# Spreading the layer-0 modulation projection around the filter MLP, with a new home for its row buffer and for the zero source of the slot table

A Trainium2 kernel in raw Bass, reviewed for correctness before it was run.

## The reference

~~~python
import math
import jax
import jax.numpy as jnp
from jax import lax
import numpy as np
D_MODEL = 1024
BATCH = 1
SEQ = 128
DEPTH = 2
DEC_BATCH = 1
DEC_SEQ = 256
PAST_LEN = 128
GRID_W = 64
N_MIXERS = 2
N_HYENA_LAYERS = (DEPTH + 1) // 2
N_ATTN_LAYERS = DEPTH // 2
SHORT_CONV = 3
FILTER_HIDDEN = 64
N_BANDS = 16
POS_EMB_DIM = 1 + 2 * N_BANDS
DECAY_TARGET = 1e-2
FAST_DECAY_PCT = 0.3
SLOW_DECAY_PCT = 1.5
N_HEADS = 16
HEAD_DIM = D_MODEL // N_HEADS
WIN_ROWS = 8
WIN_COLS = 16
Q_BLOCK = 128
N_GROUPS = 4
EXPERTS_PER_GROUP = 4
N_EXPERTS = N_GROUPS * EXPERTS_PER_GROUP
TOP_K = 2
D_EXPERT = 512
DEEPNORM_ALPHA = (2 * DEPTH) ** 0.25
DEEPNORM_BETA = (8 * DEPTH) ** -0.25
LN_EPS = 1e-5
kernel_name = 'hybrid_hyena_natten_hmoe_diffusion_step'
def _layer_norm(x, g, b):
    xf = x.astype(jnp.float32)
    mu = jnp.mean(xf, axis=-1, keepdims=True)
    var = jnp.mean(jnp.square(xf - mu), axis=-1, keepdims=True)
    y = (xf - mu) * lax.rsqrt(var + LN_EPS) * g.astype(jnp.float32) + b.astype(jnp.float32)
    return y.astype(x.dtype)
def _adaln(cond, w, b):
    mod = jax.nn.silu(cond) @ w + b
    return [m[:, None, :] for m in jnp.split(mod, 6, axis=-1)]
def _modulate(x, shift, scale):
    return x * (1 + scale) + shift
def _short_conv(x, w, b):
    L = x.shape[1]
    pad = SHORT_CONV // 2
    xp = jnp.pad(x, ((0, 0), (pad, SHORT_CONV - 1 - pad), (0, 0)))
    y = b
    for j in range(SHORT_CONV):
        y = y + xp[:, j:j + L] * w[j]
    return y
def _hyena_filter(L, f_w1, f_b1, f_w2, f_b2, f_w3, f_freq, decay):
    pos = jnp.arange(L, dtype=jnp.float32)[:, None]
    t = pos / max(L - 1, 1)
    bands = jnp.linspace(1e-4, N_BANDS - 1, N_BANDS, dtype=jnp.float32)
    ang = (2.0 * math.pi / L) * pos * bands
    feat = jnp.concatenate([t, jnp.cos(ang), -jnp.sin(ang)], axis=-1)
    h = jnp.sin(f_freq * (feat @ f_w1 + f_b1))
    h = jnp.sin(f_freq * (h @ f_w2 + f_b2))
    h = (h @ f_w3).astype(jnp.float32) * jnp.exp(-t * jnp.abs(decay).astype(jnp.float32))
    return h[:, :D_MODEL], h[:, D_MODEL:]
def _bidir_long_conv(u, h_fwd, h_bwd):
    L = u.shape[1]
    n = 2 * L
    k = jnp.concatenate([h_fwd, jnp.zeros((1, D_MODEL), jnp.float32), h_bwd[1:][::-1]], axis=0)
    k_f = jnp.fft.rfft(k, n=n, axis=0)
    u_f = jnp.fft.rfft(u.astype(jnp.float32), n=n, axis=1)
    return jnp.fft.irfft(u_f * k_f[None], n=n, axis=1)[:, :L]
def _hyena(x, w_in, b_in, conv_w, conv_b, f_w1, f_b1, f_w2, f_b2, f_w3, f_freq, decay, d_skip, w_out, b_out):
    L = x.shape[1]
    z = _short_conv(x @ w_in + b_in, conv_w, conv_b)
    x0, x1, v = jnp.split(z, 3, axis=-1)
    h_fwd, h_bwd = _hyena_filter(L, f_w1, f_b1, f_w2, f_b2, f_w3, f_freq, decay)
    u = (v * x1).astype(jnp.float32)
    y = (_bidir_long_conv(u, h_fwd, h_bwd) + u * d_skip.astype(jnp.float32)) * x0.astype(jnp.float32)
    return y.astype(x.dtype) @ w_out + b_out
def _qkv(x, w, b):
    B, L, _ = x.shape
    q, k, v = jnp.split(x @ w + b, 3, axis=-1)
    split = lambda t: t.reshape(B, L, N_HEADS, HEAD_DIM).transpose(0, 2, 1, 3)
    return split(q), split(k), split(v)
def _merge_heads(t):
    B, H, L, Dh = t.shape
    return t.transpose(0, 2, 1, 3).reshape(B, L, H * Dh)
def _context_attention(q, k, v):
    B, H, L, Dh = q.shape
    nb = L // Q_BLOCK
    scale = HEAD_DIM ** -0.5
    qb = q.reshape(B, H, nb, Q_BLOCK, Dh).transpose(2, 0, 1, 3, 4)
    def block(qi):
        s = jnp.einsum('bhqd,bhkd->bhqk', qi, k).astype(jnp.float32) * scale
        p = jax.nn.softmax(s, axis=-1).astype(v.dtype)
        return jnp.einsum('bhqk,bhkd->bhqd', p, v)
    o = lax.map(block, qb)
    return o.transpose(1, 2, 0, 3, 4).reshape(B, H, L, Dh)
def _neighbourhood_attention(q, k, v, k_ctx, v_ctx, rpb):
    B, H, L, Dh = q.shape
    rows = L // GRID_W
    kh = min(WIN_ROWS, rows)
    kw = WIN_COLS
    scale = HEAD_DIM ** -0.5
    r = jnp.arange(rows)
    row_start = jnp.clip(r - kh // 2, 0, rows - kh)
    row_idx = row_start[:, None] + jnp.arange(kh)[None, :]
    col = jnp.arange(GRID_W)
    col_start = jnp.clip(col - kw // 2, 0, GRID_W - kw)
    in_band = (col[None, :] >= col_start[:, None]) & (col[None, :] < col_start[:, None] + kw)
    dr_idx = row_idx - r[:, None] + (WIN_ROWS - 1)
    dc_idx = jnp.clip(col[None, :] - col[:, None], -(kw - 1), kw - 1) + (WIN_COLS - 1)
    bias = rpb[:, dr_idx[:, None, :, None], dc_idx[None, :, None, :]].astype(jnp.float32)
    bias = jnp.where(in_band[None, None, :, None, :], bias, -jnp.inf)
    def one_request(args):
        qi, ki, vi, kci, vci = args
        qg = qi.reshape(H, rows, GRID_W, Dh)
        kr = ki.reshape(H, rows, GRID_W, Dh)[:, row_idx]
        vr = vi.reshape(H, rows, GRID_W, Dh)[:, row_idx]
        s_loc = jnp.einsum('hrqd,hrkwd->hrqkw', qg, kr).astype(jnp.float32) * scale + bias
        s_ctx = jnp.einsum('hrqd,hcd->hrqc', qg, kci).astype(jnp.float32) * scale
        m = jnp.maximum(jnp.max(s_loc, axis=(-2, -1)), jnp.max(s_ctx, axis=-1))
        e_loc = jnp.exp(s_loc - m[..., None, None])
        e_ctx = jnp.exp(s_ctx - m[..., None])
        denom = jnp.sum(e_loc, axis=(-2, -1)) + jnp.sum(e_ctx, axis=-1)
        p_loc = (e_loc / denom[..., None, None]).astype(vi.dtype)
        p_ctx = (e_ctx / denom[..., None]).astype(vi.dtype)
        o = jnp.einsum('hrqkw,hrkwd->hrqd', p_loc, vr) + jnp.einsum('hrqc,hcd->hrqd', p_ctx, vci)
        return o.reshape(H, L, Dh)
    return lax.map(one_request, (q, k, v, k_ctx, v_ctx))
def _hier_moe(x, w_group, b_group, w_expert, b_expert, w_up, w_down):
    B, L, D = x.shape
    t = x.reshape(B * L, D)
    g_logits = (t @ w_group + b_group).astype(jnp.float32)
    g_prob = jax.nn.softmax(g_logits, axis=-1)
    g_sel = jnp.argmax(g_logits, axis=-1)
    g_w = jnp.take_along_axis(g_prob, g_sel[:, None], axis=-1)
    e_logits = (t @ w_expert + b_expert).astype(jnp.float32).reshape(-1, N_GROUPS, EXPERTS_PER_GROUP)
    e_logits = jnp.take_along_axis(e_logits, g_sel[:, None, None], axis=1)[:, 0]
    e_prob = jax.nn.softmax(e_logits, axis=-1)
    top_w, top_i = lax.top_k(e_prob, TOP_K)
    top_w = top_w / jnp.sum(top_w, axis=-1, keepdims=True)
    expert_id = g_sel[:, None] * EXPERTS_PER_GROUP + top_i
    combine = jnp.sum(jax.nn.one_hot(expert_id, N_EXPERTS, dtype=jnp.float32) * (g_w * top_w)[..., None], axis=1)
    combine = combine.astype(x.dtype)
    y = jnp.zeros_like(t)
    for e in range(N_EXPERTS):
        a, b = jnp.split(t @ w_up[e], 2, axis=-1)
        y = y + combine[:, e:e + 1] * ((jax.nn.silu(a) * b) @ w_down[e])
    return y.reshape(B, L, D)
def _normal(key, shape, scale):
    return jax.random.normal(key, shape, jnp.float32) * scale
def setup_inputs(seed: int = 0) -> dict:
    key = jax.random.key(seed)
    ks = jax.random.split(key, 40)
    D = D_MODEL
    nh, na = N_HYENA_LAYERS, N_ATTN_LAYERS
    min_decay = math.log(DECAY_TARGET) / SLOW_DECAY_PCT
    max_decay = math.log(DECAY_TARGET) / FAST_DECAY_PCT
    decay0 = jnp.tile(jnp.linspace(min_decay, max_decay, D, dtype=jnp.float32), 2)
    return {
        'x_prompt': _normal(ks[0], (BATCH, SEQ, D), 1.0),
        'x_sample': _normal(ks[1], (DEC_BATCH, DEC_SEQ, D), 1.0),
        'cache_k': _normal(ks[2], (DEC_BATCH, na, N_HEADS, PAST_LEN, HEAD_DIM), 1.0),
        'cache_v': _normal(ks[3], (DEC_BATCH, na, N_HEADS, PAST_LEN, HEAD_DIM), 1.0),
        'c': _normal(ks[4], (DEC_BATCH, D), 1.0),
        'c_ctx': _normal(ks[5], (D,), 1.0),
        'w_ada': _normal(ks[6], (DEPTH, D, 6 * D), 0.5 * D ** -0.5),
        'b_ada': _normal(ks[7], (DEPTH, 6 * D), 0.02),
        'ln_g': 1.0 + _normal(ks[8], (DEPTH, 2, D), 0.02),
        'ln_b': _normal(ks[9], (DEPTH, 2, D), 0.02),
        'hy_w_in': _normal(ks[10], (nh, D, 3 * D), D ** -0.5),
        'hy_b_in': _normal(ks[11], (nh, 3 * D), 0.02),
        'hy_conv_w': _normal(ks[12], (nh, SHORT_CONV, 3 * D), SHORT_CONV ** -0.5),
        'hy_conv_b': _normal(ks[13], (nh, 3 * D), 0.02),
        'hy_f_w1': _normal(ks[14], (nh, POS_EMB_DIM, FILTER_HIDDEN), POS_EMB_DIM ** -0.5),
        'hy_f_b1': _normal(ks[15], (nh, FILTER_HIDDEN), 0.02),
        'hy_f_w2': _normal(ks[16], (nh, FILTER_HIDDEN, FILTER_HIDDEN), FILTER_HIDDEN ** -0.5),
        'hy_f_b2': _normal(ks[17], (nh, FILTER_HIDDEN), 0.02),
        'hy_f_w3': _normal(ks[18], (nh, FILTER_HIDDEN, 2 * D), 0.1 * FILTER_HIDDEN ** -0.5),
        'hy_f_freq': 1.0 + _normal(ks[19], (nh, FILTER_HIDDEN), 0.02),
        'hy_decay': decay0[None] + _normal(ks[20], (nh, 2 * D), 0.1),
        'hy_d': _normal(ks[21], (nh, D), 0.1),
        'hy_w_out': _normal(ks[22], (nh, D, D), DEEPNORM_BETA * D ** -0.5),
        'hy_b_out': _normal(ks[23], (nh, D), 0.02),
        'na_w_qkv': _normal(ks[24], (na, D, 3 * D), D ** -0.5),
        'na_b_qkv': _normal(ks[25], (na, 3 * D), 0.02),
        'na_rpb': _normal(ks[26], (na, N_HEADS, 2 * WIN_ROWS - 1, 2 * WIN_COLS - 1), 0.02),
        'na_w_out': _normal(ks[27], (na, D, D), DEEPNORM_BETA * D ** -0.5),
        'na_b_out': _normal(ks[28], (na, D), 0.02),
        'moe_w_group': _normal(ks[29], (DEPTH, D, N_GROUPS), D ** -0.5),
        'moe_b_group': _normal(ks[30], (DEPTH, N_GROUPS), 0.01),
        'moe_w_expert': _normal(ks[31], (DEPTH, D, N_EXPERTS), D ** -0.5),
        'moe_b_expert': _normal(ks[32], (DEPTH, N_EXPERTS), 0.01),
        'moe_w_up': _normal(ks[33], (DEPTH, N_EXPERTS, D, 2 * D_EXPERT), D ** -0.5),
        'moe_w_down': _normal(ks[34], (DEPTH, N_EXPERTS, D_EXPERT, D), DEEPNORM_BETA * D_EXPERT ** -0.5),
    }
def reference(x_prompt, x_sample, cache_k, cache_v, c, c_ctx, w_ada, b_ada, ln_g, ln_b,
              hy_w_in, hy_b_in, hy_conv_w, hy_conv_b, hy_f_w1, hy_f_b1, hy_f_w2, hy_f_b2, hy_f_w3,
              hy_f_freq, hy_decay, hy_d, hy_w_out, hy_b_out,
              na_w_qkv, na_b_qkv, na_rpb, na_w_out, na_b_out,
              moe_w_group, moe_b_group, moe_w_expert, moe_b_expert, moe_w_up, moe_w_down):
    yp = x_prompt
    ys = x_sample
    cond_ctx = c_ctx[None, :]
    new_k_layers = []
    new_v_layers = []
    for i in range(DEPTH):
        j = i // N_MIXERS
        sm_p, cm_p, gm_p, sf_p, cf_p, gf_p = _adaln(cond_ctx, w_ada[i], b_ada[i])
        sm_s, cm_s, gm_s, sf_s, cf_s, gf_s = _adaln(c, w_ada[i], b_ada[i])
        hp = _modulate(yp, sm_p, cm_p)
        hs = _modulate(ys, sm_s, cm_s)
        if i % N_MIXERS == 0:
            hy = (hy_w_in[j], hy_b_in[j], hy_conv_w[j], hy_conv_b[j], hy_f_w1[j], hy_f_b1[j], hy_f_w2[j],
                  hy_f_b2[j], hy_f_w3[j], hy_f_freq[j], hy_decay[j], hy_d[j], hy_w_out[j], hy_b_out[j])
            op = _hyena(hp, *hy)
            os_ = _hyena(hs, *hy)
        else:
            qp, kp, vp = _qkv(hp, na_w_qkv[j], na_b_qkv[j])
            op = _merge_heads(_context_attention(qp, kp, vp)) @ na_w_out[j] + na_b_out[j]
            new_k_layers.append(kp)
            new_v_layers.append(vp)
            qs, ks_, vs = _qkv(hs, na_w_qkv[j], na_b_qkv[j])
            att = _neighbourhood_attention(qs, ks_, vs, cache_k[:, j], cache_v[:, j], na_rpb[j])
            os_ = _merge_heads(att) @ na_w_out[j] + na_b_out[j]
        yp = _layer_norm(DEEPNORM_ALPHA * yp + gm_p * op, ln_g[i, 0], ln_b[i, 0])
        ys = _layer_norm(DEEPNORM_ALPHA * ys + gm_s * os_, ln_g[i, 0], ln_b[i, 0])
        moe = (moe_w_group[i], moe_b_group[i], moe_w_expert[i], moe_b_expert[i], moe_w_up[i], moe_w_down[i])
        fp = _hier_moe(_modulate(yp, sf_p, cf_p), *moe)
        fs = _hier_moe(_modulate(ys, sf_s, cf_s), *moe)
        yp = _layer_norm(DEEPNORM_ALPHA * yp + gf_p * fp, ln_g[i, 1], ln_b[i, 1])
        ys = _layer_norm(DEEPNORM_ALPHA * ys + gf_s * fs, ln_g[i, 1], ln_b[i, 1])
    new_k = jnp.stack(new_k_layers, axis=1)
    new_v = jnp.stack(new_v_layers, axis=1)
    return (yp, ys, new_k, new_v)
_drawn_inputs = setup_inputs
def setup_inputs(seed=0):
    import zlib
    import numpy as np
    out = dict(_drawn_inputs(seed))
    spreads = {}
    factors = {'cache_k': 6.262,
     'cache_v': 5.239,
     'hy_b_in': 23.334,
     'hy_conv_b': 23.684,
     'hy_f_b1': 8.0,
     'hy_f_b2': 8.0,
     'hy_f_freq': 25.355,
     'hy_decay': 21.646,
     'hy_d': 4.04,
     'hy_b_out': 8.0,
     'na_b_qkv': 3.008,
     'na_rpb': 64.0,
     'na_b_out': 8.0,
     'moe_b_group': 64.0,
     'moe_b_expert': 62.745}
    for name, (base, spread) in spreads.items():
        noise = np.random.default_rng([zlib.crc32(name.encode()), seed]).standard_normal(out[name].shape)
        drawn = base * np.exp(spread * noise) if base else spread * noise
        out[name] = jnp.asarray(drawn.astype(out[name].dtype))
    for name, factor in factors.items():
        out[name] = (out[name] * factor).astype(out[name].dtype)
    return out
~~~

## The kernel before

This version passed the check below.

Parts that the change does not touch are left out, as marked.

~~~python
import math
from contextlib import ExitStack
import numpy as np
import concourse.bass as bass
from concourse import mybir
D = 1024
KT = D // 128
PROMPT, SAMPLE = 128, 256
TOK = PROMPT + SAMPLE
TT = TOK // 128
COND = [0, 1, 1]
DEPTH = 2
HEADS, DH = 16, 64
PAST = 128
GRID_W, ROWS, WIN_ROWS, WIN_COLS = 64, SAMPLE // 64, 8, 16
RPB_C = 2 * WIN_COLS - 1
RPB_H = (2 * WIN_ROWS - 1) * RPB_C
RPB_WIN = 5 * RPB_C + GRID_W
EXPERTS, GROUPS, PER_GROUP = 16, 4, 4
FE = 512
SLOT_TOK = 128
MAX_NB = TOK // SLOT_TOK
MAX_BLOCKS = 2 * TOK // SLOT_TOK + EXPERTS
FH, FEAT = 64, 33
ALPHA = (2 * DEPTH) ** 0.25
LN_EPS = 1e-5
PAD = TOK + 3
SEQ_AT = [(0, PROMPT, 1), (PROMPT, TOK, PROMPT + 2)]
TILE_AT = [1, PROMPT + 2, PROMPT + 2 + 128]
NEG = -1.0e30
RING = 6
ADA_EARLY = 6
ADA_W, IN_W, OUT_W, QKV_W = 12, 6, 2, 6
MOE_W = 3 * EXPERTS
W_AT, W_N = {}, {}
_at = 0
for _name, _n in [("ada0", ADA_W), ("in", IN_W), ("out0", OUT_W), ("ada1", ADA_EARLY), ("moe0", MOE_W),
                  ("ada1late", ADA_W - ADA_EARLY), ("qkv", QKV_W), ("out1", OUT_W), ("moe1", MOE_W)]:
    W_AT[_name], W_N[_name] = _at, _n
    _at += _n
G_AT = {}
_at = 0
for _name, _n in [("vec", 2), ("ada0", 24), ("mlp", 2), ("filt", 12), ("filtK", 12), ("gm0", 4), ("xm0", 8),
                  ("in", 24), ("ut", 6), ("dft", 12), ("inv", 8), ("out0", 6), ("ada1a", 4), ("gf0", 4), ("xf0", 8),
                  ("logit0", 1), ("ada1b", 4), ("rank0", 1), ("tok0", 6), ("ada1c", 4), ("ada1d", 12),
                  ("gm1", 4), ("xm1", 8), ("qk", 16), ("v", 6), ("kout", 2), ("kctx", 2),
                  ("ot", 8), ("out1", 6), ("gf1", 4), ("xf1", 8), ("logit1", 1), ("rank1", 1), ("tok1", 6)]:
    G_AT[_name] = _at
    _at += _n
ADA_SEG = {0: [("ada0", 0, 12)], 1: [("ada1a", 0, 2), ("ada1b", 2, 2), ("ada1c", 4, 2), ("ada1d", ADA_EARLY, 6)]}
def ada_piece(l, n):
    return W_AT["ada1late"] + n - ADA_EARLY if l == 1 and n >= ADA_EARLY else W_AT[f"ada{l}"] + n
def ada_row(n):
    return 0 if n == 0 else 2 * n - 1
def ada_col(n, count):
    return min(2 * n + 2, 2 * count - 1)
V_ADA, V_CC, V_CS, V_BQK = 0, 96, 104, 112
V_BIN, V_CW, V_CB = 128, 152, 224
DFT_COLS = 2560
MC_TRI, MC_ONES, MC_BEFORE, MC_THR = 0, 128, 256, 512
MC_PREF = MC_THR + MAX_NB
MC_COLS = MC_PREF + 4
def shape_constants():
# ... lines 64 to 89 left out
    band = np.tile(np.where(band, 0.0, NEG), (2, 1)).astype(np.float32)
# ... lines 91 to 98 left out
def build(nc, A, y_prompt, y_sample, new_k, new_v):
    f32, i32 = mybir.dt.float32, mybir.dt.int32
    ACT = mybir.ActivationFunctionType
    ALU = mybir.AluOpType
    AX = mybir.AxisListType.X
    ctx = ExitStack()
    with ctx:
# ... lines 106 to 108 left out
        RA = RING * 16384
        RX0 = RA + 12288 + 12384
        RTOK = RX0 + 12384
        RK = RTOK + 12288
        RM = RK + 24576
        RS = RM + 15872
# ... lines 115 to 125 left out
        Y = at("Y", [128, 3, 2, D], RA)
# ... lines 127 to 144 left out
        K = at("K", [128, 3, 2, D], RK)
# ... lines 146 to 153 left out
        P = at("P", [128, 3, 384], RM + 8192)
        PT = at("PT", [128, 2, 384], RM + 12800)
# ... lines 156 to 170 left out
        R = at("R", [128, 64], RM + 2112)
# ... lines 172 to 175 left out
        idxf = at("idxf", [128, 2, TT], RM + 4096)
        idx = at("idx", [128, 2, TT], RM + 4128, i32)
        pos = at("pos", [128, TT, 16], RM + 4160)
        wk = at("wk", [128, 2, TT], RM + 4352)
        xg = at("xg", [128, KT, SLOT_TOK], RM + 5888)
        sa = at("sa", [128, 4, SLOT_TOK], RM + 9984)
        he = at("he", [128, 4, SLOT_TOK], RM + 12032)
        xraw = at("xraw", [SLOT_TOK, D], RK + 12288)
        ysb = at("ysb", [SLOT_TOK, D], RK + 16384)
        arow = [at("arow", [2, 2, 512], RA + 12288), at("arow_late", [2, 2, 512], RX0)]
        o = RS
        x = at("x", [128, TT, D], o); o += 12288
        gate = at("gate", [128, 2, D], o); o += 8192
        ident = at("ident", [128, 128], o); o += 512
        VT = at("VT", [128, 248], o); o += 992
        mod = [at(f"mod{l}", [128, 48, 2], o + 384 * l) for l in range(2)]; o += 768
        scond = at("scond", [128, KT, 2], o); o += 64
        cols = at("cols", [128, 8], o); o += 32
        band = at("band", [128, GRID_W], o); o += 256
# ... lines 195 to 203 left out
        ps = [ctx.enter_context(nc.psum_tensor(f"bank{i}", [128, 512], f32)) for i in range(8)]
        slots = nc.dram_tensor("slots", [(MAX_BLOCKS + 2) * SLOT_TOK, D], f32).ap()
        def sem(name):
            return ctx.enter_context(nc.semaphore(name))
# ... lines 208 to 239 left out
        def wait_group(eng, g):
            eng.wait_ge(group_ready, g + 1)
        def wait_evacuated(eng, g):
            eng.wait_ge(evacuated[g % 8], g // 8 + 1)
# ... lines 244 to 247 left out
        def _(sp):
# ... lines 249 to 262 left out
            def wait_slot_free(i):
# ... lines 264 to 266 left out
                for l in range(DEPTH):
                    m = W_AT[f"moe{l}"]
                    if m <= j < m + MOE_W:
                        sp.wait_ge(expert_done[l], (j - m) // 3 + 1)
                        return
                sp.wait_ge(group_ready, last_group(j) + 1)
            def load(i, src, k):
                wait_slot_free(i)
                sp.dma_start(w_view(i, k, 4096 // k), src.rearrange("(k p) n -> p k n", p=128)
                             ).then_inc(w_loaded[i % RING], 16)
            def experts(l):
# ... lines 278 to 284 left out
                        free(c)
                        src = (up[bass.ds(e, 1), :, c * FE:(c + 1) * FE] if c < 2 else down[bass.ds(e, 1), :, :])
                        piece(i0 + c, src, 8 if c < 2 else 4, 512 if c < 2 else 1024, None)
                for e in range(2):
                    expert(e, first + 3 * e, lambda c, e=e: wait_slot_free(first + 3 * e + c))
                with sp.Fori(1, EXPERTS // 2) as p:
                    for half in range(2):
                        expert(2 * p + half, first + 3 * half,
                               lambda c, half=half: sp.wait_ge(expert_done[l], 2 * p + half - 1) if c == 0 else None)
            sp.wait_ge(first_in, 128)
            for s in range(ADA_W):
                load(W_AT["ada0"] + s, A["w_ada"][0][:, s * 512:(s + 1) * 512], 8)
            for s in range(IN_W):
                load(W_AT["in"] + s, A["hy_w_in"][0][:, s * 512:(s + 1) * 512], 8)
            for s in range(OUT_W):
                load(W_AT["out0"] + s, A["hy_w_out"][0][:, s * 512:(s + 1) * 512], 8)
            for s in range(ADA_EARLY):
                load(ada_piece(1, s), A["w_ada"][1][:, s * 512:(s + 1) * 512], 8)
            experts(0)
            for s in range(ADA_EARLY, ADA_W):
                if s == ADA_EARLY + 4:
                    sp.wait_ge(moe_sems[0]["rows_back2_"], 32)
                load(ada_piece(1, s), A["w_ada"][1][:, s * 512:(s + 1) * 512], 8)
            for s in range(QKV_W):
# ... lines 309 to 312 left out
            for t in range(TT):
                sp.wait_ge(ln_done, 3 * TT + t + 1)
                dst = y_prompt[0] if t == 0 else y_sample[0, (t - 1) * 128:t * 128, :]
                sp.dma_start(dst, x[:, t, :]).then_inc(y_out, 16)
            sp.wait_ge(y_out, 48)
        @block.gpsimd
        def _(pool):
            def row_to_all(dst, src, n):
                return pool.dma_start(dst, bass.AP(src.tensor, src.offset, [[0, 128], [1, n]]))
            pool.dma_start(feat[:], A["k_feat"]).then_inc(filt_in, 16)
            pool.dma_start(fw1[:], A["hy_f_w1"][0]).then_inc(filt_in, 16)
            pool.dma_start(fw2[:], A["hy_f_w2"][0]).then_inc(filt_in, 16)
            pool.dma_start(fw3[:], A["hy_f_w3"][0]).then_inc(filt_in, 16)
            pool.dma_start(cols[:], A["k_cols"]).then_inc(filt_in, 16)
            for i, n in enumerate(("hy_f_b1", "hy_f_b2", "hy_f_freq")):
                pool.dma_start(fcol[:, i:i + 1], A[n].rearrange("a (p o) -> p (a o)", o=1)).then_inc(filt_in, 16)
            row_to_all(dabs[:], A["hy_decay"], 2 * D).then_inc(filt_in, 16)
            pool.dma_start(dft[:], A["k_dft"]).then_inc(dft_in, 16)
            pool.dma_start(band[:], A["k_band"]).then_inc(dft_in, 16)
            pool.dma_start(tmp[0:1, :, :].rearrange("p a n -> p (a n)"), A["hy_d"]).then_inc(dft_in, 16)
            nc.gpsimd.memset(gate[:, 0, :], 0.0).then_inc(zero_ready, 1)
            pool.wait_ge(zero_ready, 1)
            pool.wait_ge(mod_ready, 1)
            pool.dma_start(slots.rearrange("(a p) d -> p a d", p=128),
                           gate[:, 0, :].unsqueeze(1).to_broadcast([128, (MAX_BLOCKS + 2) * SLOT_TOK // 128, D])
                           ).then_inc(zeros_out, 16)
            def load_rows(l, which, bias):
                if bias is not None:
                    row_to_all(rows[:, 0, :], bias, D).then_inc(rows_in, 16)
                row_to_all(rows[:, 1, :], A["ln_g"][l, which], D).then_inc(rows_in, 16)
                row_to_all(rows[:, 2, :], A["ln_b"][l, which], D).then_inc(rows_in, 16)
            def moe_side(l):
                S = moe_sems[l]
                pool.wait_ge(ln_done, TT * (2 * l + 1))
                pool.dma_start(wr[:, :, 0:4], A["moe_w_group"][l].rearrange("(k p) n -> p k n", p=128)).then_inc(moe_in, 16)
# ... lines 348 to 351 left out
                load_rows(l, 1, None)
                pool.wait_ge(zeros_out, 16)
                wait_all_evacuated(pool, G_AT[f"tok{l}"] + 6)
                pool.wait_ge(idx_ready, l + 1)
# ... lines 356 to 360 left out
                pool.wait_ge(S["slots_filled"], 96)
                pool.dma_start(xraw[:], slots[0:SLOT_TOK, :]).then_inc(S["xraw0_in"], 16)
                pool.wait_ge(all_stored, l + 1)
                for t in range(TT):
# ... lines 365 to 372 left out
            for i in range(2):
                src = A["na_rpb_rev"]
                first = RPB_H - (WIN_ROWS - 3) * RPB_C - WIN_COLS - (RPB_WIN - 1) + i * RPB_C
                pool.dma_start(rpb[i * GRID_W:(i + 1) * GRID_W, :, :],
                               bass.AP(src.tensor, first, [[1, GRID_W], [RPB_H, HEADS], [1, RPB_WIN]])).then_inc(att_in, 16)
            pool.dma_start(kraw[:].rearrange("t (h d) -> t h d", d=DH),
                           A["cache_k"][0, 0].rearrange("h t d -> t h d")).then_inc(att_in, 16)
# ... lines 380 to 384 left out
            for n in range(2 * HEADS):
# ... lines 386 to 389 left out
                nc.gpsimd.tensor_tensor(
                    bm[:, n % 4, :].rearrange("p (r c) -> p r c", c=GRID_W),
                    bass.AP(win.tensor, win.offset, [list(win.ap[0]), [-RPB_C, ROWS], [-1, GRID_W]]),
                    band[:].unsqueeze(1).to_broadcast([128, ROWS, GRID_W]), ALU.add).then_inc(bm_ready, 1)
            pool.wait_ge(o_evac, 6)
            pool.wait_ge(kv_out, 32)
# ... lines 396 to 398 left out
        def _(pe):
            def bank(g):
                if g >= 8:
                    wait_evacuated(pe, g - 8)
                return ps[g % 8]
            def mm(out, lhsT, rhs, first=True, last=True):
                return nc.tensor.matmul(out, lhsT, rhs, start=first, stop=last)
            def ada(l, seg):
                name, first, count = ADA_SEG[l][seg]
                for n in range(count + 1):
                    if n < count:
# ... lines 410 to 412 left out
                        w = w_view(i, 8, 512)
                        for k in range(KT):
                            last = mm(out[0:2, :], scond[:, k, :], w[:, k, :], k == 0, k == KT - 1)
                        last.then_inc(group_ready, 1)
                    if n >= 1:
                        out = bank(G_AT[name] + ada_col(n - 1, count))
                        wait_evacuated(pe, G_AT[name] + ada_row(n - 1))
                        for f in range(4):
                            last = nc.tensor.transpose(out[:, 2 * f:2 * f + 2],
                                                       arow[seg // 3][:, (first + n - 1) % 2, f * 128:(f + 1) * 128],
                                                       ident[0:2, 0:2])
                        last.then_inc(group_ready, 1)
            def gates(name, l, first_col):
                for c in range(2):
                    for h in range(2):
                        g = G_AT[name] + 2 * c + h
                        out = bank(g)
                        for j in range(4):
                            col = mod[l][:, first_col + 4 * h + j, c:c + 1]
                            last = mm(out[:, j * 128:(j + 1) * 128], col.to_broadcast([128, 128]), ident[:])
                        last.then_inc(group_ready, 1)
            def transpose_tiles(name, src, count):
                for j in range(count):
                    out = bank(G_AT[name] + j)
                    for t in range(TT):
                        last = nc.tensor.transpose(out[:, t * 128:(t + 1) * 128], src[:, t, j * 128:(j + 1) * 128], ident[:])
                    last.then_inc(group_ready, 1)
            def to_tokens(name, src):
                for t in range(TT):
                    for h in range(2):
                        out = bank(G_AT[name] + 2 * t + h)
                        for j in range(4):
                            last = nc.tensor.transpose(out[:, j * 128:(j + 1) * 128], src(4 * h + j, t), ident[:])
                        last.then_inc(group_ready, 1)
            pe.wait_ge(first_in, 128)
            out = bank(0)
            nc.tensor.transpose(out[:, 0:128], V1[:], ident[:]).then_inc(group_ready, 1)
            out = bank(1)
            nc.tensor.transpose(out[:, 0:120], V2[0:120, :], ident[0:120, 0:120]).then_inc(group_ready, 1)
            pe.wait_ge(scond_ready, 1)
            ada(0, 0)
            pe.wait_ge(filt_in, 144)
            mm(bank(G_AT["mlp"])[0:FH, 0:TOK], fw1[:], feat[:]).then_inc(group_ready, 1)
            pe.wait_ge(mh_ready, 1)
            mm(bank(G_AT["mlp"] + 1)[0:FH, 0:TOK], fw2[:], mh1[:]).then_inc(group_ready, 1)
            pe.wait_ge(mh_ready, 2)
            for t in range(TT):
                for h in range(2):
                    for d in range(2):
                        mm(bank(G_AT["filt"] + 4 * t + 2 * h + d)[:, :], mh2[:, t * 128:(t + 1) * 128],
                           fw3[:, d * D + h * 512:d * D + (h + 1) * 512]).then_inc(group_ready, 1)
            Cs = dft[:, 0:512].rearrange("p (k f) -> p k f", k=2)
            Ss = dft[:, 512:1024].rearrange("p (k f) -> p k f", k=2)
            Ci = dft[:, 1024:1536].rearrange("p (k f) -> p k f", k=2)
            Si = dft[:, 1536:2048].rearrange("p (k f) -> p k f", k=2)
            Cp, Sp, Cpi, Spi = (dft[:, 2048 + 128 * q:2176 + 128 * q] for q in range(4))
            def spectrum(name, cos_src, sin_src):
                for q in range(3):
                    for h in range(2):
                        for r in range(2):
                            out = bank(G_AT[name] + 4 * q + 2 * h + r)
# ... lines 474 to 477 left out
                            else:
                                for k in range(2):
                                    last = mm(out[:, :], (Cs, Ss)[r][:, k, (q - 1) * 128:q * 128], src[:, 1 + k, cs],
                                              k == 0, k == 1)
                            last.then_inc(group_ready, 1)
            pe.wait_ge(dft_in, 48)
            pe.wait_ge(taps_ready, 1)
            spectrum("filtK", hsum, hdif)
            pe.wait_ge(mod_ready, 1)
            gates("gm0", 0, 16)
            pe.wait_ge(x_in, 32)
            transpose_tiles("xm0", x, KT)
            wait_all_evacuated(pe, G_AT["in"])
            for s in range(IN_W):
# ... lines 492 to 494 left out
                for f in range(4):
                    out = bank(G_AT["in"] + 4 * s + f)
                    for k in range(KT):
                        last = mm(out[:, 0:TOK], w[:, k, f * 128:(f + 1) * 128], hT[:, k, :], k == 0, k == KT - 1)
                    last.then_inc(group_ready, 1)
            pe.wait_ge(u_ready, 1)
            to_tokens("ut", lambda j, t: uT[:, j, TILE_AT[t]:TILE_AT[t] + 128])
# ... lines 502 to 504 left out
            for j in range(KT):
# ... lines 506 to 510 left out
                for q in range(2):
                    for r in range(2):
                        last = mm(out[:, 128:TOK], Y[:, 1 + q, r, js], (Ci, Si)[r][:, q, :], n == 0, n == 3)
                        n += 1
                last.then_inc(group_ready, 1)
            wait_all_evacuated(pe, G_AT["out0"])
            def project_out(l, src):
                for t in range(TT):
                    for h in range(OUT_W):
# ... lines 520 to 523 left out
                        for k in range(KT):
                            last = mm(out[:, :], src[:, k, t * 128:(t + 1) * 128], w[:, k, :], k == 0, k == KT - 1)
                        last.then_inc(group_ready, 1)
            def moe(l):
                S = moe_sems[l]
# ... lines 529 to 536 left out
                for t in range(TT):
                    for k in range(KT):
                        last = mm(out[:, 20 * t:20 * t + 20], hT[:, k, t * 128:(t + 1) * 128], wr[:, k, :], k == 0, k == KT - 1)
                last.then_inc(group_ready, 1)
                if l == 0:
                    ada(1, 1)
# ... lines 543 to 549 left out
                for u in range(TT):
                    last = mm(out[:, 48:64], ones, Msel[:, u, :], u == 0, u == TT - 1)
                last.then_inc(group_ready, 1)
                to_tokens(f"tok{l}", lambda j, t: hT[:, j, t * 128:(t + 1) * 128])
                if l == 0:
                    ada(1, 2)
                wait_all_evacuated(pe, G_AT["ada1c"] + 4 if l == 0 else G_AT["tok1"] + 6)
                pe.wait_ge(nb_ready, l + 1)
                first = W_AT[f"moe{l}"]
# ... lines 559 to 563 left out
                pe.wait_ge(S["xraw0_in"], 16)
                flip_block()
                with pe.Fori(0, EXPERTS // 2) as p:
                    for half in range(2):
                        i0 = first + 3 * half
                        nb = pe.value_load(NBi[0:1, bass.ds(2 * p + half, 1)], min_val=1, max_val=MAX_NB)
                        base = pe.value_load(NBi[0:1, bass.ds(2 * p + half + 16, 1)], min_val=0, max_val=MAX_BLOCKS)
                        for c in range(3):
                            pe.wait_ge(w_loaded[(i0 + c) % RING], 16 * p + 16 * ((i0 + c) // RING + 1))
                            mm(ps[7][:, 0:2], ident[:], ident[:, 0:2])
                        wa, wb, wd = w_view(i0, 8, 512), w_view(i0 + 1, 8, 512), w_view(i0 + 2, 4, 1024)
                        with pe.Fori(0, nb) as b:
                            w1 = base + b + 1
                            pe.wait_ge(S["xg_ready"], w1 * 2)
                            for out, w, name in ((ps[1], wa, "a_ready"), (ps[2], wb, "b_ready")):
                                for f in range(4):
                                    for k in range(KT):
                                        last = mm(out[:, f * SLOT_TOK:(f + 1) * SLOT_TOK], w[:, k, f * 128:(f + 1) * 128],
                                                  xg[:, k, :], k == 0, k == KT - 1)
                                last.then_inc(S[name], 1)
                            pe.wait_ge(S["xraw_in"], w1 * 16)
                            flip_block()
                            pe.wait_ge(S["he_ready"], w1)
                            for h in range(2):
                                for k in range(4):
                                    last = mm(ps[3 + h][0:SLOT_TOK, :], he[:, k, :], wd[:, k, h * 512:(h + 1) * 512],
                                              k == 0, k == 3)
                                last.then_inc(S[f"y{h}_ready"], 1)
                        mm(ps[7][:, 0:2], ident[:], ident[:, 0:2]).then_inc(expert_done[l], 1)
                pe.wait_ge(blocks_done, 2 * l + 2)
            project_out(0, yT)
            moe(0)
            ada(1, 3)
            pe.wait_ge(mod_ready, 2)
            gates("gm1", 1, 16)
            pe.wait_ge(ln_done, TT * 2)
            transpose_tiles("xm1", x, KT)
            wait_all_evacuated(pe, G_AT["qk"])
            for s in range(4):
# ... lines 603 to 605 left out
                for f in range(4):
                    out = bank(G_AT["qk"] + 4 * s + f)
                    for k in range(KT):
                        last = mm(out[:, 0:TOK], w[:, k, f * 128:(f + 1) * 128], hT[:, k, :], k == 0, k == KT - 1)
                    last.then_inc(group_ready, 1)
            for h in range(2):
                i = W_AT["qkv"] + 4 + h
                wait_weights(pe, i)
                w = w_view(i, 8, 512)
                for t in range(TT):
                    out = bank(G_AT["v"] + TT * h + t)
                    for k in range(KT):
                        last = mm(out[:, :], hT[:, k, t * 128:(t + 1) * 128], w[:, k, :], k == 0, k == KT - 1)
                    last.then_inc(group_ready, 1)
            pe.wait_ge(att_in, 80)
            for h in range(2):
                out = bank(G_AT["kout"] + h)
                for j in range(4):
                    last = nc.tensor.transpose(out[:, j * 128:(j + 1) * 128], kraw[:, (4 * h + j) * 128:(4 * h + j + 1) * 128], ident[:])
                last.then_inc(group_ready, 1)
            for h in range(2):
                out = bank(G_AT["kctx"] + h)
                for j in range(4):
                    last = nc.tensor.transpose(out[:, j * 128:(j + 1) * 128], kT[:, 4 * h + j, 0:128], ident[:])
                last.then_inc(group_ready, 1)
            wait_all_evacuated(pe, G_AT["ot"])
            units = TT * HEADS
# ... lines 633 to 679 left out
        def _(act):
            act.dma_start(V1[0:96, :], A["b_ada"].rearrange("l (f p) -> (l f) p", p=128)).then_inc(first_in, 16)
            act.dma_start(V1[96:104, :], A["c_ctx"].rearrange("(f p) -> f p", p=128)).then_inc(first_in, 16)
            act.dma_start(V1[104:112, :], A["c"].rearrange("a (f p) -> (a f) p", p=128)).then_inc(first_in, 16)
            act.dma_start(V1[112:128, :], A["na_b_qkv"][:, 0:2 * D].rearrange("a (f p) -> (a f) p", p=128)).then_inc(first_in, 16)
            act.dma_start(ident[:], A["k_ident"]).then_inc(first_in, 16)
            act.dma_start(V2[0:24, :], A["hy_b_in"].rearrange("a (f p) -> (a f) p", p=128)).then_inc(first_in, 16)
            act.dma_start(V2[24:96, :], A["hy_conv_w"][0].rearrange("j (f p) -> (j f) p", p=128)).then_inc(first_in, 16)
            act.dma_start(V2[96:120, :], A["hy_conv_b"].rearrange("a (f p) -> (a f) p", p=128)).then_inc(first_in, 16)
            act.dma_start(x[:, 0, :], A["x_prompt"][0]).then_inc(x_in, 16)
            act.dma_start(x[:, 1:3, :], A["x_sample"][0].rearrange("(t p) d -> p t d", p=128)).then_inc(x_in, 16)
            act.wait_ge(cond_cols, 1)
            nc.scalar.activation(scond[:, :, :].rearrange("p k c -> p c k"),
                                 VT[:, V_CC:V_CC + 16].rearrange("p (c k) -> p c k", c=2), ACT.Silu).then_inc(scond_ready, 1)
            def ada(l, seg, from_=0, to=ADA_W + 1):
                name, first, count = ADA_SEG[l][seg]
                for n in range(from_, min(to, count + 1)):
                    if n < count:
                        g = G_AT[name] + ada_row(n)
                        wait_group(act, g)
                        nc.scalar.activation(arow[seg // 3][:, (first + n) % 2, :], ps[g % 8][0:2, :], ACT.Copy
                                             ).then_inc(evacuated[g % 8], 1)
                    if n >= 1:
                        g = G_AT[name] + ada_col(n - 1, count)
                        f = 4 * (first + n - 1)
                        wait_group(act, g)
                        nc.scalar.activation(mod[l][:, f:f + 4, :].rearrange("p f c -> p (f c)"), ps[g % 8][:, 0:8],
                                             ACT.Copy).then_inc(evacuated[g % 8], 1)
            ada(0, 0)
            act.wait_ge(marg_ready, 1)
            nc.scalar.activation(mh1[:], marg[:], ACT.Sin).then_inc(mh_ready, 1)
            act.wait_ge(marg_ready, 2)
            nc.scalar.activation(mh2[:], marg[:], ACT.Sin).then_inc(mh_ready, 1)
            act.wait_ge(dabs_ready, 1)
            for t in range(TT):
                nc.scalar.activation(decay[:, t, :], dabs[:], ACT.Exp, scale=cols[:, t:t + 1]).then_inc(decay_ready, 1)
            act.wait_ge(taps_ready, 1)
            for n in range(12):
                g = G_AT["filtK"] + n
                q, h, r = n // 4, n // 2 % 2, n % 2
                wait_group(act, g)
                nc.scalar.activation(K[:, q, r, h * 512:(h + 1) * 512], ps[g % 8][:, :], ACT.Copy).then_inc(evacuated[g % 8], 1)
            def modulate_odd(name, l, shift, scale):
                for j in range(1, KT, 2):
                    g = G_AT[name] + j
                    wait_group(act, g)
# ... lines 726 to 728 left out
                    last.then_inc(evacuated[g % 8], 1)
            act.wait_ge(mod_ready, 1)
            modulate_odd("xm0", 0, 0, 8)
            act.wait_ge(guards_ready, 1)
# ... lines 733 to 754 left out
            def moe(l):
                S = moe_sems[l]
# ... lines 757 to 830 left out
            for h in range(2):
                g = G_AT["kctx"] + h
                wait_group(act, g)
                nc.scalar.activation(kst[:, h * 512:(h + 1) * 512], ps[g % 8][:, :], ACT.Copy).then_inc(evacuated[g % 8], 1)
            for h in range(2):
                wait_evacuated(act, G_AT["kctx"] + h)
# ... lines 837 to 846 left out
            def flipped(u):
                n = 128 if u < HEADS else 384
                act.wait_ge(t_ready, u + 1)
                if u >= 2:
                    act.wait_ge(pv_done, u - 1)
                nc.scalar.activation(PT[:, u % 2, 0:n], ps[3 + u % 2][:, 0:n], ACT.Copy).then_inc(pt_ready, 1)
            for n in range(units + 2):
                if n < units:
# ... lines 855 to 860 left out
        def _(dve):
# ... lines 862 to 874 left out
            wait_evacuated(dve, 1)
            def ada(l):
                name, _, count = ADA_SEG[l][-1]
                wait_all_evacuated(dve, G_AT[name] + 2 * count)
                link(v.tensor_tensor(mod[l][:], mod[l][:], VT[:, V_ADA + 48 * l:V_ADA + 48 * l + 48].unsqueeze(2
                                     ).to_broadcast([128, 48, 2]), ALU.add))
                link(v.tensor_scalar_add(mod[l][:, 8:16, :], mod[l][:, 8:16, :], 1.0))
                v.tensor_scalar_add(mod[l][:, 32:40, :], mod[l][:, 32:40, :], 1.0).then_inc(mod_ready, 1)
                dve.wait_ge(mod_ready, l + 1)
            dve.wait_ge(filt_in, 144)
            v.scalar_tensor_tensor(out=dabs[:], in0=dabs[:], scalar=-1.0, in1=dabs[:], op0=ALU.mult, op1=ALU.max).then_inc(dabs_ready, 1)
            ada(0)
            two_pi = 2.0 * math.pi
            c1 = float(np.float32(6.28125))
            c2 = float(np.round((two_pi - c1) * 2 ** 20) / 2 ** 20)
            c3 = float(np.float32(two_pi - c1 - c2))
            magic = float(1.5 * 2 ** 23)
            for n in range(2):
                g = G_AT["mlp"] + n
                wait_group(dve, g)
                v.tensor_scalar(marg[:], ps[g % 8][0:FH, 0:TOK], fcol[:, n:n + 1], fcol[:, 2:3], ALU.add, ALU.mult
                                ).then_inc(evacuated[g % 8], 1)
                wait_evacuated(dve, g)
                link(v.tensor_scalar(mrnd[:], marg[:], 1.0 / two_pi, magic, ALU.mult, ALU.add))
                link(v.tensor_scalar_add(mrnd[:], mrnd[:], -magic))
                for c in (c1, c2, c3):
                    link(v.scalar_tensor_tensor(out=marg[:], in0=mrnd[:], scalar=-c, in1=marg[:], op0=ALU.mult, op1=ALU.add))
                v.tensor_scalar(marg[:], marg[:], 3.1415925, -3.1415925, ALU.min, ALU.max).then_inc(marg_ready, 1)
            for t in range(TT):
                dve.wait_ge(decay_ready, t + 1)
# ... lines 905 to 913 left out
                    wait_evacuated(dve, g + 1)
                    link(v.scalar_tensor_tensor(out=hsum[:, t, hs], in0=ftmp[:, 1, :], scalar=cols[:, 3 + t:4 + t],
                                                in1=ftmp[:, 0, :], op0=ALU.mult, op1=ALU.add))
                    link(v.tensor_tensor(hdif[:, t, hs], ftmp[:, 0, :], ftmp[:, 1, :], ALU.subtract))
            dve.wait_ge(dft_in, 48)
            skip = tmp[0:1, :, :].rearrange("p a n -> p (a n)")
            link(v.tensor_tensor(hsum[0:1, 0, :], hsum[0:1, 0, :], skip, ALU.add))
            v.tensor_tensor(hsum[0:1, 1, :], hsum[0:1, 1, :], skip, ALU.add).then_inc(taps_ready, 1)
            dve.wait_ge(taps_ready, 1)
            def gates(name):
                for n in range(4):
                    g = G_AT[name] + n
                    wait_group(dve, g)
                    v.tensor_copy(gate[:, n // 2, (n % 2) * 512:(n % 2 + 1) * 512], ps[g % 8][:, :]).then_inc(evacuated[g % 8], 1)
            def modulate_even(name, l, shift, scale):
                for j in range(0, KT, 2):
                    g = G_AT[name] + j
                    wait_group(dve, g)
                    for c, (a, b) in enumerate(((0, PROMPT), (PROMPT, TOK))):
                        last = v.tensor_scalar(hT[:, j, a:b], ps[g % 8][:, a:b], mod[l][:, scale + j, c:c + 1],
                                               mod[l][:, shift + j, c:c + 1], ALU.mult, ALU.add)
                    last.then_inc(evacuated[g % 8], 1)
            dve.wait_ge(zeros_out, 16)
            gates("gm0")
            link(v.memset(zt[:], 0.0))
            v.memset(acc[:], 0.0).then_inc(guards_ready, 1)
            dve.wait_ge(guards_ready, 1)
            modulate_even("xm0", 0, 0, 8)
            for n in range(24):
                g = G_AT["in"] + n
                part, j = divmod(n, KT)
                wait_evacuated(dve, g)
                z, a = zt[:, n % 2, :], acc[:, n % 2, :]
                W = PAD - 2
# ... lines 948 to 952 left out
                v.scalar_tensor_tensor(out=dst, in0=z[:, 2:2 + W], scalar=tap[2], in1=a[:, 1:1 + W],
                                       op0=ALU.mult, op1=ALU.add).then_inc(z_used, 1)
                dve.wait_ge(z_used, n + 1)
                if part == 2:
                    ins = v.tensor_tensor(uT[:, j, 1:1 + W], uT[:, j, 1:1 + W], a[:, 1:1 + W], ALU.mult)
                    if j == KT - 1:
                        ins.then_inc(u_ready, 1)
                    else:
                        link(ins)
            for n in range(6):
                q, h = divmod(n, 2)
                hs = slice(h * 512, (h + 1) * 512)
                gc = G_AT["dft"] + 2 * n
                wait_group(dve, gc)
                wait_group(dve, gc + 1)
                uc, us = ps[gc % 8], ps[(gc + 1) % 8]
                link(v.tensor_tensor(Y[:, q, 0, hs], uc[:, :], K[:, q, 0, hs], ALU.mult))
                v.tensor_tensor(Y[:, q, 1, hs], uc[:, :], K[:, q, 1, hs], ALU.mult).then_inc(evacuated[gc % 8], 1)
                link(v.tensor_tensor(tmp[:, 0, :], us[:, :], K[:, q, 1, hs], ALU.mult))
                v.tensor_tensor(tmp[:, 1, :], us[:, :], K[:, q, 0, hs], ALU.mult).then_inc(evacuated[(gc + 1) % 8], 1)
                wait_evacuated(dve, gc)
                wait_evacuated(dve, gc + 1)
                link(v.tensor_tensor(Y[:, q, 0, hs], Y[:, q, 0, hs], tmp[:, 0, :], ALU.subtract))
                v.tensor_tensor(Y[:, q, 1, hs], Y[:, q, 1, hs], tmp[:, 1, :], ALU.add).then_inc(Y_ready, 1)
                dve.wait_ge(Y_ready, n + 1)
            for j in range(KT):
# ... lines 979 to 1027 left out
            def moe(l):
                S = moe_sems[l]
# ... lines 1030 to 1161 left out
_INS = ["x_prompt", "x_sample", "cache_k", "cache_v", "c", "c_ctx", "w_ada", "b_ada", "ln_g", "ln_b",
# ... lines 1163 to 1166 left out
_OUTS = [("y_prompt", (1, PROMPT, D)), ("y_sample", (1, SAMPLE, D)),
         ("new_k", (1, 1, HEADS, PROMPT, DH)), ("new_v", (1, 1, HEADS, PROMPT, DH))]
def kernel(**inputs):
# ... lines 1170 to 1175 left out
    aps = {n: nc.dram_tensor(f"in_{n}", a.shape, mybir.dt.from_np(a.dtype), kind="ExternalInput").ap()
           for n, a in arrays.items()}
    outs = [nc.dram_tensor(f"out_{n}", s, mybir.dt.float32, kind="ExternalOutput").ap() for n, s in _OUTS]
# ... lines 1179 to 1182 left out
~~~

## The change

The twelve layer-0 adaLN pieces are split into four segments and interleaved with the filter MLP and filter taps, so the PE has filter work to do while modulation weights stream in. The layer-0 row buffer moves into the unused second half of `gate`. The zero source for `slots` moves from `gate` to `tmp`, so the first gates no longer wait for that large store. The first weight load starts before the small vector loads finish, and the MoE marker matmuls shrink to a 2 by 2 output.

~~~diff
--- before.py
+++ after.py
@@ -39,16 +39,18 @@
     W_AT[_name], W_N[_name] = _at, _n
     _at += _n
 G_AT = {}
 _at = 0
-for _name, _n in [("vec", 2), ("ada0", 24), ("mlp", 2), ("filt", 12), ("filtK", 12), ("gm0", 4), ("xm0", 8),
+for _name, _n in [("vec", 2), ("ada0a", 6), ("mlp0", 1), ("ada0b", 4), ("mlp1", 1),
+                  ("ada0c", 4), ("filt", 12), ("ada0d", 10), ("filtK", 12), ("gm0", 4), ("xm0", 8),
                   ("in", 24), ("ut", 6), ("dft", 12), ("inv", 8), ("out0", 6), ("ada1a", 4), ("gf0", 4), ("xf0", 8),
                   ("logit0", 1), ("ada1b", 4), ("rank0", 1), ("tok0", 6), ("ada1c", 4), ("ada1d", 12),
                   ("gm1", 4), ("xm1", 8), ("qk", 16), ("v", 6), ("kout", 2), ("kctx", 2),
                   ("ot", 8), ("out1", 6), ("gf1", 4), ("xf1", 8), ("logit1", 1), ("rank1", 1), ("tok1", 6)]:
     G_AT[_name] = _at
     _at += _n
-ADA_SEG = {0: [("ada0", 0, 12)], 1: [("ada1a", 0, 2), ("ada1b", 2, 2), ("ada1c", 4, 2), ("ada1d", ADA_EARLY, 6)]}
+ADA_SEG = {0: [("ada0a", 0, 3), ("ada0b", 3, 2), ("ada0c", 5, 2), ("ada0d", 7, 5)],
+            1: [("ada1a", 0, 2), ("ada1b", 2, 2), ("ada1c", 4, 2), ("ada1d", ADA_EARLY, 6)]}
 def ada_piece(l, n):
     return W_AT["ada1late"] + n - ADA_EARLY if l == 1 and n >= ADA_EARLY else W_AT[f"ada{l}"] + n
 def ada_row(n):
     return 0 if n == 0 else 2 * n - 1
@@ -181,9 +183,12 @@
         sa = at("sa", [128, 4, SLOT_TOK], RM + 9984)
         he = at("he", [128, 4, SLOT_TOK], RM + 12032)
         xraw = at("xraw", [SLOT_TOK, D], RK + 12288)
         ysb = at("ysb", [SLOT_TOK, D], RK + 16384)
-        arow = [at("arow", [2, 2, 512], RA + 12288), at("arow_late", [2, 2, 512], RX0)]
+        arow_at = {0: at("arow0", [2, 2, 512], RS + 12288 + 4096), 1: at("arow1", [2, 2, 512], RA + 12288),
+                   2: at("arow2", [2, 2, 512], RX0)}
+        def arow(l, seg):
+            return arow_at[l + (l == 1 and seg == 3)]
         o = RS
         x = at("x", [128, TT, D], o); o += 12288
         gate = at("gate", [128, 2, D], o); o += 8192
         ident = at("ident", [128, 128], o); o += 512
@@ -290,10 +295,11 @@
                 with sp.Fori(1, EXPERTS // 2) as p:
                     for half in range(2):
                         expert(2 * p + half, first + 3 * half,
                                lambda c, half=half: sp.wait_ge(expert_done[l], 2 * p + half - 1) if c == 0 else None)
-            sp.wait_ge(first_in, 128)
             for s in range(ADA_W):
+                if s == 1:
+                    sp.wait_ge(first_in, 128)
                 load(W_AT["ada0"] + s, A["w_ada"][0][:, s * 512:(s + 1) * 512], 8)
             for s in range(IN_W):
                 load(W_AT["in"] + s, A["hy_w_in"][0][:, s * 512:(s + 1) * 512], 8)
             for s in range(OUT_W):
@@ -329,14 +335,14 @@
             row_to_all(dabs[:], A["hy_decay"], 2 * D).then_inc(filt_in, 16)
             pool.dma_start(dft[:], A["k_dft"]).then_inc(dft_in, 16)
             pool.dma_start(band[:], A["k_band"]).then_inc(dft_in, 16)
             pool.dma_start(tmp[0:1, :, :].rearrange("p a n -> p (a n)"), A["hy_d"]).then_inc(dft_in, 16)
-            nc.gpsimd.memset(gate[:, 0, :], 0.0).then_inc(zero_ready, 1)
+            pool.wait_ge(taps_ready, 1)
+            nc.gpsimd.memset(tmp[:], 0.0).then_inc(zero_ready, 1)
             pool.wait_ge(zero_ready, 1)
-            pool.wait_ge(mod_ready, 1)
             pool.dma_start(slots.rearrange("(a p) d -> p a d", p=128),
-                           gate[:, 0, :].unsqueeze(1).to_broadcast([128, (MAX_BLOCKS + 2) * SLOT_TOK // 128, D])
-                           ).then_inc(zeros_out, 16)
+                           tmp[:].rearrange("p a n -> p (a n)").unsqueeze(1
+                           ).to_broadcast([128, (MAX_BLOCKS + 2) * SLOT_TOK // 128, D])).then_inc(zeros_out, 16)
             def load_rows(l, which, bias):
                 if bias is not None:
                     row_to_all(rows[:, 0, :], bias, D).then_inc(rows_in, 16)
                 row_to_all(rows[:, 1, :], A["ln_g"][l, which], D).then_inc(rows_in, 16)
@@ -418,9 +424,9 @@
                         out = bank(G_AT[name] + ada_col(n - 1, count))
                         wait_evacuated(pe, G_AT[name] + ada_row(n - 1))
                         for f in range(4):
                             last = nc.tensor.transpose(out[:, 2 * f:2 * f + 2],
-                                                       arow[seg // 3][:, (first + n - 1) % 2, f * 128:(f + 1) * 128],
+                                                       arow(l, seg)[:, (first + n - 1) % 2, f * 128:(f + 1) * 128],
                                                        ident[0:2, 0:2])
                         last.then_inc(group_ready, 1)
             def gates(name, l, first_col):
                 for c in range(2):
@@ -451,17 +457,20 @@
             nc.tensor.transpose(out[:, 0:120], V2[0:120, :], ident[0:120, 0:120]).then_inc(group_ready, 1)
             pe.wait_ge(scond_ready, 1)
             ada(0, 0)
             pe.wait_ge(filt_in, 144)
-            mm(bank(G_AT["mlp"])[0:FH, 0:TOK], fw1[:], feat[:]).then_inc(group_ready, 1)
+            mm(bank(G_AT["mlp0"])[0:FH, 0:TOK], fw1[:], feat[:]).then_inc(group_ready, 1)
+            ada(0, 1)
             pe.wait_ge(mh_ready, 1)
-            mm(bank(G_AT["mlp"] + 1)[0:FH, 0:TOK], fw2[:], mh1[:]).then_inc(group_ready, 1)
+            mm(bank(G_AT["mlp1"])[0:FH, 0:TOK], fw2[:], mh1[:]).then_inc(group_ready, 1)
+            ada(0, 2)
             pe.wait_ge(mh_ready, 2)
             for t in range(TT):
                 for h in range(2):
                     for d in range(2):
                         mm(bank(G_AT["filt"] + 4 * t + 2 * h + d)[:, :], mh2[:, t * 128:(t + 1) * 128],
                            fw3[:, d * D + h * 512:d * D + (h + 1) * 512]).then_inc(group_ready, 1)
+            ada(0, 3)
             Cs = dft[:, 0:512].rearrange("p (k f) -> p k f", k=2)
             Ss = dft[:, 512:1024].rearrange("p (k f) -> p k f", k=2)
             Ci = dft[:, 1024:1536].rearrange("p (k f) -> p k f", k=2)
             Si = dft[:, 1536:2048].rearrange("p (k f) -> p k f", k=2)
@@ -569,9 +578,9 @@
                         nb = pe.value_load(NBi[0:1, bass.ds(2 * p + half, 1)], min_val=1, max_val=MAX_NB)
                         base = pe.value_load(NBi[0:1, bass.ds(2 * p + half + 16, 1)], min_val=0, max_val=MAX_BLOCKS)
                         for c in range(3):
                             pe.wait_ge(w_loaded[(i0 + c) % RING], 16 * p + 16 * ((i0 + c) // RING + 1))
-                            mm(ps[7][:, 0:2], ident[:], ident[:, 0:2])
+                            mm(ps[7][0:2, 0:2], ident[:, 0:2], ident[:, 0:2])
                         wa, wb, wd = w_view(i0, 8, 512), w_view(i0 + 1, 8, 512), w_view(i0 + 2, 4, 1024)
                         with pe.Fori(0, nb) as b:
                             w1 = base + b + 1
                             pe.wait_ge(S["xg_ready"], w1 * 2)
@@ -588,9 +597,9 @@
                                 for k in range(4):
                                     last = mm(ps[3 + h][0:SLOT_TOK, :], he[:, k, :], wd[:, k, h * 512:(h + 1) * 512],
                                               k == 0, k == 3)
                                 last.then_inc(S[f"y{h}_ready"], 1)
-                        mm(ps[7][:, 0:2], ident[:], ident[:, 0:2]).then_inc(expert_done[l], 1)
+                        mm(ps[7][0:2, 0:2], ident[:, 0:2], ident[:, 0:2]).then_inc(expert_done[l], 1)
                 pe.wait_ge(blocks_done, 2 * l + 2)
             project_out(0, yT)
             moe(0)
             ada(1, 3)
@@ -696,9 +705,9 @@
                 for n in range(from_, min(to, count + 1)):
                     if n < count:
                         g = G_AT[name] + ada_row(n)
                         wait_group(act, g)
-                        nc.scalar.activation(arow[seg // 3][:, (first + n) % 2, :], ps[g % 8][0:2, :], ACT.Copy
+                        nc.scalar.activation(arow(l, seg)[:, (first + n) % 2, :], ps[g % 8][0:2, :], ACT.Copy
                                              ).then_inc(evacuated[g % 8], 1)
                     if n >= 1:
                         g = G_AT[name] + ada_col(n - 1, count)
                         f = 4 * (first + n - 1)
@@ -707,13 +716,16 @@
                                              ACT.Copy).then_inc(evacuated[g % 8], 1)
             ada(0, 0)
             act.wait_ge(marg_ready, 1)
             nc.scalar.activation(mh1[:], marg[:], ACT.Sin).then_inc(mh_ready, 1)
-            act.wait_ge(marg_ready, 2)
-            nc.scalar.activation(mh2[:], marg[:], ACT.Sin).then_inc(mh_ready, 1)
             act.wait_ge(dabs_ready, 1)
             for t in range(TT):
                 nc.scalar.activation(decay[:, t, :], dabs[:], ACT.Exp, scale=cols[:, t:t + 1]).then_inc(decay_ready, 1)
+                ada(0, 1, t, t + 1)
+            act.wait_ge(marg_ready, 2)
+            nc.scalar.activation(mh2[:], marg[:], ACT.Sin).then_inc(mh_ready, 1)
+            ada(0, 2)
+            ada(0, 3)
             act.wait_ge(taps_ready, 1)
             for n in range(12):
                 g = G_AT["filtK"] + n
                 q, h, r = n // 4, n // 2 % 2, n % 2
@@ -882,16 +894,15 @@
                 v.tensor_scalar_add(mod[l][:, 32:40, :], mod[l][:, 32:40, :], 1.0).then_inc(mod_ready, 1)
                 dve.wait_ge(mod_ready, l + 1)
             dve.wait_ge(filt_in, 144)
             v.scalar_tensor_tensor(out=dabs[:], in0=dabs[:], scalar=-1.0, in1=dabs[:], op0=ALU.mult, op1=ALU.max).then_inc(dabs_ready, 1)
-            ada(0)
             two_pi = 2.0 * math.pi
             c1 = float(np.float32(6.28125))
             c2 = float(np.round((two_pi - c1) * 2 ** 20) / 2 ** 20)
             c3 = float(np.float32(two_pi - c1 - c2))
             magic = float(1.5 * 2 ** 23)
             for n in range(2):
-                g = G_AT["mlp"] + n
+                g = G_AT[f"mlp{n}"]
                 wait_group(dve, g)
                 v.tensor_scalar(marg[:], ps[g % 8][0:FH, 0:TOK], fcol[:, n:n + 1], fcol[:, 2:3], ALU.add, ALU.mult
                                 ).then_inc(evacuated[g % 8], 1)
                 wait_evacuated(dve, g)
@@ -919,8 +930,9 @@
             skip = tmp[0:1, :, :].rearrange("p a n -> p (a n)")
             link(v.tensor_tensor(hsum[0:1, 0, :], hsum[0:1, 0, :], skip, ALU.add))
             v.tensor_tensor(hsum[0:1, 1, :], hsum[0:1, 1, :], skip, ALU.add).then_inc(taps_ready, 1)
             dve.wait_ge(taps_ready, 1)
+            ada(0)
             def gates(name):
                 for n in range(4):
                     g = G_AT[name] + n
                     wait_group(dve, g)
@@ -932,9 +944,8 @@
                     for c, (a, b) in enumerate(((0, PROMPT), (PROMPT, TOK))):
                         last = v.tensor_scalar(hT[:, j, a:b], ps[g % 8][:, a:b], mod[l][:, scale + j, c:c + 1],
                                                mod[l][:, shift + j, c:c + 1], ALU.mult, ALU.add)
                     last.then_inc(evacuated[g % 8], 1)
-            dve.wait_ge(zeros_out, 16)
             gates("gm0")
             link(v.memset(zt[:], 0.0))
             v.memset(acc[:], 0.0).then_inc(guards_ready, 1)
             dve.wait_ge(guards_ready, 1)
@@ -958,8 +969,9 @@
                     if j == KT - 1:
                         ins.then_inc(u_ready, 1)
                     else:
                         link(ins)
+            dve.wait_ge(zeros_out, 16)
             for n in range(6):
                 q, h = divmod(n, 2)
                 hs = slice(h * 512, (h + 1) * 512)
                 gc = G_AT["dft"] + 2 * n
~~~

## The check

The check is the build for the chip, then a run in the instruction-level simulator with its race detector on. The run must end, and the outputs must be finite and agree with the reference within bounds. The ways it can end:

A. it passes
B. a data race: two accesses to the same memory (SBUF, PSUM or DRAM) that nothing orders, a PSUM bank conflict among them
C. a semaphore race: a wait that different increments can meet, or an increment or clear that is not ordered with a wait and can change what the wait sees
D. deadlock or hang: instructions wait on each other for ever, whether the build finds the cycle, the simulator stops, or the run times out
E. NaN or inf turns up in an output or on the way
F. wrong values: finite, but they differ from the reference by more than the check allows
G. a read of memory that was never written or still holds another tile's data, or an access out of bounds
H. the build refuses the kernel: no space, an operand or instruction that the hardware rules do not allow, or a check of the builder such as low-precision accumulation
I. the chip stops the program with an error

## The review, before the run

**Group numbering.** The new entries are vec 0-1, ada0a 2-7, mlp0 8, ada0b 9-12, mlp1 13, ada0c 14-17, filt 18-29 and ada0d 30-39. `filtK` still starts at 40. The PE issues exactly that order: `ada(0, 0)`, mlp0, `ada(0, 1)`, mlp1, `ada(0, 2)`, filt, `ada(0, 3)`. `ada_row` and `ada_col` stay dense:
- Count 3: rows 0,1,3 and columns 2,4,5.
- Count 2: rows 0,1 and columns 2,3.
- Count 5: rows 0,1,3,5,7 and columns 2,4,6,8,9.

**ACT side.** `ada(0, 1, t, t + 1)` over three values of `t` covers n = 0, 1, 2, which is `count + 1` trips. Segments b, c and d start at pieces 3, 5 and 7, so `mod` columns 0-47 are each written once.

**PSUM banks.** Each group passes through `bank(g)`, which waits for `g - 8`. Increments of one `evacuated` semaphore are therefore serial, even when ACT and DVE alternate. Group 30 waits for 22 from DVE, and group 40 waits for 32 from ACT.

**Deadlock.**
- `ada(0, 1)` on the PE needs ACT past `marg_ready` 1 and `dabs_ready`. DVE provides these from group 8 and `filt_in`.
- mlp1 needs `mh_ready` 1, which ACT gives before the segment.
- DVE's second pass needs group 13, and ACT then needs `marg_ready` 2.
- DVE's `ada(0)` now follows `taps_ready` and waits for all groups below 40. The PE and ACT reach those without `mod_ready`. No cycle.

**marg reuse.** DVE's second write waits for group 13. That group waited for `mh_ready` 1, so ACT's read for `mh1` is over.

**arow double buffer.** Slot `(first + n) % 2` is rewritten after row n is ready. The column transpose of n-2 has a lower group number. Across segments 0 to 1, slot 1 was last read at group 6 and is rewritten after group 9.

**arow0 over `gate[:, 1, :]`.** `RS + 12288 + 4096` is the second half of `gate`, and 4096 bytes fit exactly. DVE writes it in `gates("gm0")`, after its wait on every group below 40. Those evacuations follow the PE transposes. Pool no longer touches `gate`. The lookup gives 0, 1 or 2 as intended, with `arow2` only for layer 1 segment 3.

**Zero source.** DVE reads `tmp[0:1]` in two adds; the first is linked and the second raises `taps_ready`. Pool waits on it, clears all of `tmp`, waits on `zero_ready`, then stores. The next visible write of `tmp` is in the dft loop, now behind `dve.wait_ge(zeros_out, 16)`. The broadcast shape is still [128, 24, 1024]. Scatters still wait for `zeros_out`.

**Weights.** The SP wait on `first_in` moves after piece 0, whose ring slot is untouched before. Ring reuse follows group numbers; the unseen `last_group` must go through `ADA_SEG`, as split layer 1 already required.

**Marker matmuls.** `ident[:, 0:2]` as both operands gives a 2 by 2 output, matching `ps[7][0:2, 0:2]`. They start and stop themselves, and PE order still puts `expert_done` after the expert's reads. The TensorE skill page states that matmuls finish in program order.

**Numerics and first writes.** The arithmetic is unchanged. `arow0`, `tmp` and `mod` are fully written before being read.

**Least trusted.** The address map is only partly visible. `decay` is now written between `mh1` and `mh2`, while the PE reads `mh1` and `fw2` and DVE rewrites `marg` and `mrnd`. Earlier, `marg_ready` 2 separated them. An overlap there would be a race. So would `ftmp` in the second half of `gate`, or `zt` or `acc` over `tmp`. Rough sizes allow a layout without these: `dabs`, `fw3`, `feat`, `fw1`, `fw2` and four MLP buffers total exactly 24576 bytes, the size of the `K` region. `dft` plus `tmp` takes 14336 of RM's 15872 bytes, leaving no room for both `zt` and `acc` beside `dft`. Moving `arow` off RA fits an author who checked overlaps.

Chances: A 76%, B 11%, C 1%, D 3%, E 1%, F 4%, G 1%, H 2%, I 1%.

Forecast: A

## The result

The version passed the check.

## Why

The pass shows that the run ended with no race reported and with values in bounds. The lines below explain why at the riskiest places. The slips named were not run.

**DVE's place in the new order.** DVE's `ada(0)` waits with `wait_all_evacuated(dve, G_AT[name] + 2 * count)`, that is 30 + 10 = 40, so on every group below `filtK`. It now stands after the MLP loop, the filter loop and `taps_ready`, so DVE has done its own share of those groups first.

Had it stayed before the MLP loop, it would have hung. DVE would stop there ahead of its write of `marg` in code order. ACT would stand at `act.wait_ge(marg_ready, 1)`, and the PE would stop inside `ada(0, 1)`, waiting for ACT to evacuate group 9. DVE would then wait for groups that the PE issues only after DVE's own later work.

**ACT's split segment.** `ada(0, 1, t, t + 1)` runs for t = 0, 1, 2. Segment 1 has two pieces, so `min(to, count + 1)` allows n = 0, 1, 2, and all of groups 9-12 are evacuated. The fit rests on `TT` being at least `count + 1`. A third piece in that segment would lose its last column, and the PE would later wait for that bank for ever.

**The row buffer in `gate`.** `arow0` starts at `RS + 12288 + 4096` and holds 2 × 512 × 4 = 4096 bytes on each of two partitions, which is exactly the byte range of `gate[:, 1, :]` there. DVE writes that half in `gates("gm0")`, after its wait on groups 0-39. The column groups among them are transposed from `arow0`, and their evacuation follows the PE's read.

Inside the buffer, the index `(first + n) % 2` carries on across segments. Slot 1 is last read for group 6 (piece 1) and is written again after group 9 (piece 3) is ready. An index restarting at zero in each segment would put pieces 2 and 3 both in slot 0. The seam would then need the PE's read for group 7 to order it, and it has that too, because 7 precedes 9.

**`tmp` as zero source.** DVE's last read of the skip row carries `.then_inc(taps_ready, 1)`. Pool waits for it, clears `tmp`, waits for `zero_ready` and stores. The next printed write of `tmp` is in the dft loop, behind the moved `dve.wait_ge(zeros_out, 16)`. Dropping that wait would leave the store's read and DVE's write unordered, which is a race.

**The early weight load.** Only piece 0 goes ahead of `first_in`. The earlier version, which passed, let the ring loads start after `first_in`, with no printed wait for the PE's transposes of `V1` and `V2`. Without such a wait, had `V1` or `V2` lain under ring slot 0, that order would already have been a race with the PE's reads.

**Marker matmuls.** `ident[:, 0:2]` twice gives a 2 by 2 result, as `ps[7][0:2, 0:2]` asks. The new output lies inside the old one, so it touches no byte of the bank that the passing version did not.

**Not settled.** The addresses of `marg`, `mh1`, `decay`, `ftmp`, `zt` and `acc` are not printed. Their new overlaps in time are shown safe only by the pass. The body of `last_group` is not printed either, nor is the margin on the values.

## On a chip

The Pool-issued store to `slots` can now run beside DVE's work after `taps_ready`, where before it could run beside DVE's MLP and filter work. The SBUF page of the Trainium skill says that two-port DVE instructions can hold back descriptor generation for such a DMA, so the wait on `zeros_out` may cost time on a chip. By the code this can delay the store but not reorder it. Nothing shown gives a run or a timing on a chip.

## The review in hindsight

The forecast was right. Two steps decided it: following DVE's `ada(0)` to its new place ("The PE and ACT reach those without `mod_ready`. No cycle."), and closing the `tmp` reuse with the moved wait on `zeros_out`.

Two supports were weaker than they read. "`dft` plus `tmp` takes 14336 of RM's 15872 bytes" gives a correct sum, but no printed line places either buffer in that region. The same holds for the 24576-byte total: the sizes add up, but the placement is a guess. The review did call the map only partly visible and named it as the least trusted place.

"whose ring slot is untouched before" was stated without a line. A better argument was available: by the printed lines, the passing version already let ring loads run beside the PE's reads of `V1` and `V2`.

## What to carry to other kernels

When work is spread into segments between other work, renumber the groups and walk each engine's order again. A wait that covers all the segments must come after that engine's own share of what now lies between them, where the wait or the later segments depend on that share.
When a scratch buffer moves into half of another buffer, or a buffer becomes the source of a long DMA, find its next writer and the wait in front of it; here these were `gates("gm0")` behind DVE's wait on groups 0-39, and the dft loop behind `zeros_out`.
Where a loop over one quantity drives the steps of another, as `TT` drives `count + 1` here, count both ends, since too few trips leave groups that are never evacuated.
